# A change to a kernel

A Trainium2 kernel in Tile. Each change is traced through the code before it is run; then its result is given, and at the end why.

## The inputs

From the reference program:

~~~python
D_MODEL = 1024
BATCH = 1
SEQ = 2048
DEPTH = 1
DEC_BATCH = 8
DEC_SEQ = 4
PAST_LEN = 4096
PAGE_SIZE = 128
D_MIX = D_MODEL
N_HEADS_ATT = 8
HEAD_DIM = 64
D_ATT = N_HEADS_ATT * HEAD_DIM
N_GROUPS_SGU = 8
SGU_GROUP_DIM = 64
D_SGU = N_GROUPS_SGU * SGU_GROUP_DIM
CHUNK = 128
BRANCHES = ((128, 1), (512, 4), (2048, 16))
WINDOW = max(w for w, _ in BRANCHES)
Q_BLOCK = 128
N_BUCKETS = 32
MAX_DISTANCE = WINDOW
D_FF = -(-8 * D_MODEL // (3 * 256)) * 256
D_IN = 3 * D_ATT + 2 * D_SGU
EPS = 1e-6
NEG_INF = -1e30
kernel_name = "hymba_dilated_sgu_decoder_step"
_drawn_inputs = setup_inputs
def setup_inputs(seed: int = 0) -> dict:
    key = jax.random.key(seed)
    ks = jax.random.split(key, 20)
    wb = min(WINDOW, PAST_LEN)
    f32 = jnp.float32
    nrm = lambda k, shape: jax.random.normal(k, shape, dtype=f32)
    return {
        "x_prompt": nrm(ks[0], (BATCH, SEQ, D_MODEL)),
        "x_sample": nrm(ks[1], (DEC_BATCH, DEC_SEQ, D_MODEL)),
        "cache_k_win": nrm(ks[2], (DEPTH, DEC_BATCH, wb, N_HEADS_ATT, HEAD_DIM)),
        "cache_v_win": nrm(ks[3], (DEPTH, DEC_BATCH, wb, N_HEADS_ATT, HEAD_DIM)),
        "norm1_g": 1.0 + 0.02 * nrm(ks[4], (DEPTH, D_MODEL)),
        "w_in": nrm(ks[5], (DEPTH, D_MODEL, D_IN)) * D_MODEL ** -0.5,
        "sgu_ln_g": 1.0 + 0.02 * nrm(ks[6], (DEPTH, D_SGU)),
        "sgu_ln_b": 0.02 * nrm(ks[7], (DEPTH, D_SGU)),
        "sgu_w": nrm(ks[8], (DEPTH, N_GROUPS_SGU, CHUNK, CHUNK)) * CHUNK ** -0.5,
        "sgu_b": 1.0 + 0.02 * nrm(ks[9], (DEPTH, N_GROUPS_SGU, CHUNK)),
        "w_out": nrm(ks[10], (DEPTH, D_MIX, D_MODEL)) * D_MIX ** -0.5,
        "norm2_g": 1.0 + 0.02 * nrm(ks[11], (DEPTH, D_MODEL)),
        "w_gate": nrm(ks[12], (DEPTH, D_MODEL, D_FF)) * D_MODEL ** -0.5,
        "w_up": nrm(ks[13], (DEPTH, D_MODEL, D_FF)) * D_MODEL ** -0.5,
        "w_down": nrm(ks[14], (DEPTH, D_FF, D_MODEL)) * D_FF ** -0.5,
        "rel_bias": 0.5 * nrm(ks[15], (N_BUCKETS, N_HEADS_ATT)),
        "final_g": 1.0 + 0.02 * nrm(ks[16], (D_MODEL,)),
    }
def setup_inputs(seed=0):
    import zlib
    import numpy as np
    out = dict(_drawn_inputs(seed))
    spreads = {}
    factors = {'norm1_g': 2.871,
     'sgu_ln_g': 2.743,
     'sgu_ln_b': 2.849,
     'sgu_b': 4.716,
     'norm2_g': 4.571,
     'final_g': 2.854}
    for name, (base, spread) in spreads.items():
        noise = np.random.default_rng([zlib.crc32(name.encode()), seed]).standard_normal(out[name].shape)
        drawn = base * np.exp(spread * noise) if base else spread * noise
        out[name] = jnp.asarray(drawn.astype(out[name].dtype))
    for name, factor in factors.items():
        out[name] = (out[name] * factor).astype(out[name].dtype)
    return out
~~~

## The kernel

This version passes the check below. Parts that the changes do not touch are left out, as marked.

~~~python
import math
from contextlib import ExitStack
import numpy as np
import concourse.bass as bass
import concourse.tile as tile
from concourse import mybir
from concourse._compat import with_exitstack
from concourse.masks import make_identity
F32 = mybir.dt.float32
F32R = mybir.dt.float32r
AF = mybir.ActivationFunctionType
OP = mybir.AluOpType
AX = mybir.AxisListType
ET = mybir.EngineType
PSUM = bass.MemoryType.PSUM
DRAM = bass.MemoryType.DRAM
P = 128
T = 2048
NT = T // P
D = 1024
KD = D // P
H = 8
C = 64
DA = 512
FF = 2816
NF = FF // P
NJ = 10
SB = 8
ST = 4
SR = SB * ST
WB = 2048
EPS = 1e-6
# ... lines 33 to 38 stand in the diff
    PHASES = ("early", "exp", "low", "scores", "turn", "mid", "values", "out", "misc", "store")
    def __init__(self):
        self.events = []
        self.n = 0
    def at(self, step, phase, fn, *args):
        self.events.append((step, self.PHASES.index(phase), self.n, fn, args))
        self.n += 1
    def run(self, end):
        now = sorted((v for v in self.events if v[0] < end), key=lambda v: v[:3])
        self.events = [v for v in self.events if v[0] >= end]
        for v in now:
            v[3](*v[4])
@with_exitstack
def hymba_step(ctx: ExitStack, tc: tile.TileContext, A: dict, O: dict):
    nc = tc.nc
    sync, act, dve, pool, pe = nc.sync, nc.scalar, nc.vector, nc.gpsimd, nc.tensor
    consts = ctx.enter_context(tc.tile_pool(name="consts", bufs=1))
    psum = ctx.enter_context(tc.tile_pool(name="psum", bufs=2, space=PSUM))
    dram = ctx.enter_context(tc.tile_pool(name="dram", bufs=1, space=DRAM))
# ... lines 58 to 60 left out
    turn = [0, 0, 0, 0]
# ... lines 62 to 66 left out
        return psum.tile([P, 512], F32, name="ps_%s%d" % ("ttoo"[which], which), tag="b%d" % which, bufs=1)
    def ps_m(which=None):
        if which is None:
            turn[3] = which = (turn[3] + 1) % 4
        return pool_["pm"].tile([P, 512], F32, name="ps_m%d" % which, tag="m%d" % which, bufs=1)
    def ps_o():
        turn[1] ^= 1
        return bank(2 + turn[1])
    def ps_t(which=None):
        if which is None:
            turn[0] = (turn[0] + 1) % len(ring)
            which = ring[turn[0]]
        return bank(which)
    def ps_a():
        turn[2] = (turn[2] + 1) % 3
# ... lines 82 to 90 left out
    zs_d = dram.tile([3, SR, DA], F32, name="zs_d")
# ... lines 92 to 96 left out
    ident = consts.tile([P, P], F32, name="ident")
# ... lines 98 to 101 left out
    def small(tag, width, bufs, rows=P):
        return consts.tile([P, width], F32, name=tag, tag=tag, bufs=bufs)[:rows]
    def split_sb(hi, lo, src, eng_hi=None, eng_lo=None):
# ... lines 105 to 127 left out
        for src, dst, b, q in pieces[:n]:
# ... lines 129 to 132 left out
    at = plan.at
    ctx.enter_context(tc.manual_schedule(engines={ET.PE, ET.DVE, ET.Activation, ET.Pool, ET.SP}))
    rp = right.enter_context(tc.tile_pool(name="rp", bufs=1, side="right"))
    def zn_tile():
        return rp.tile([P, 512], F32, name="zn", tag="zn", bufs=3)
    def pair_tile(dtype=F32R):
        return rp.tile([P, 2, 512], dtype, name="pair", tag="pair", bufs=2)
    def wide_tile(name):
        return rp.tile([P, 4, 512], F32R, name=name, tag="wide", bufs=2)
    def raw_tile():
        return rp.tile([P, 512], F32, name="raw", tag="raw", bufs=RAW)
    RAW = 3
# ... lines 145 to 147 left out
    gp = gate_stack.enter_context(tc.tile_pool(name="gp", bufs=1, side="right"))
    sp = left.enter_context(tc.tile_pool(name="sp", bufs=1))
    def big_raw():
        return gp.tile([P, KD, P], F32, name="xr", tag="xr", bufs=3)
    def quad_tile():
        return gp.tile([P, 4, DA], F32, name="un", tag="un", bufs=2)
    xT = {}
# ... lines 155 to 161 left out
        xT[t] = (xh, xl)
    ORDER = ("qkugv", "ugqkv")
    COL = {"q": 0, "k": DA, "v": 2 * DA, "u": 3 * DA, "g": 4 * DA}
    W = {}
    def w_load(n):
        half, ki, k = n // (5 * KD), n // KD % 5, n % KD
        c0 = COL[ORDER[half][ki]]
# ... lines 169 to 193 left out
        act.activation(x, x, AF.Square, accum_out=ss[:, t:t + 1])
# ... lines 195 to 224 left out
    xs = consts.tile([P, KD, 2 * SR], F32R, name="xs", tag="cats").rearrange("p k (a b) -> p k a b", a=2)
# ... lines 226 to 241 left out
    un, vn, outs = {}, {}, {}
# ... lines 243 to 265 left out
        act.activation(z, ps, AF.Copy, scale=(rstdn if key == "q" else rstd)[:, t:t + 1])
    def transposed(which, key, t):
        z = zn[key, t]
        pt = zn[which, t] = ps_t()
# ... lines 270 to 272 left out
        pt = zn[which, t]
# ... lines 274 to 304 left out
        act.activation(src, src, AF.Copy, scale=r)
# ... lines 306 to 312 left out
    def gate_split(t):
        if t % 4 == 0:
            vn[t // 4] = (wide_tile("vnh"), wide_tile("vnl"))
        vh, vl = vn[t // 4]
# ... lines 317 to 321 left out
    def gates(g, g2):
        zn["gate", g, g2] = pt = ps_t()
        vh, vl = vn[g]
# ... lines 325 to 329 left out
    def gates_u(g, g2):
        pt = zn.pop(("gate", g, g2))
        for e in range(2):
            gg = g2 * 2 + e
            u = un[g].rearrange("p n (g c) -> p n g c", g=H)[:, :, gg, :]
            dve.scalar_tensor_tensor(u, pt[:, e * 256:(e + 1) * 256].rearrange("p (n c) -> p n c", n=4),
                                     sgb[:, gg:gg + 1], u, op0=OP.add, op1=OP.mult)
    def gated(g, ct):
        pt = zn["so", g, ct] = ps_t()
        for n in range(4):
            pe.transpose(pt[:, n * P:(n + 1) * P], un[g][:, n, ct * P:(ct + 1) * P], ident)
    def gated_copy(g, ct):
        pt = zn["so", g, ct]
        zn["so", g, ct] = so = gp.tile([P, 512], F32, name="so", tag="so", bufs=2)
        act.activation(so, pt, AF.Copy)
    def store_gated(g, ct):
        sync.dma_start(cat_d[ct * P:(ct + 1) * P, g * 512:(g + 1) * 512], zn.pop(("so", g, ct)))
    def sample_rows(kind, ps):
# ... lines 348 to 353 left out
        act.activation(t_, ps[SR:2 * SR, :], AF.Copy, scale=sc[SR:2 * SR])
        dve.scalar_tensor_tensor(z, ps[0:SR, :], sc[0:SR], t_, op0=OP.mult, op1=OP.add)
# ... lines 356 to 358 left out
    def sample_store(kind):
        z = zn["s", kind]
        sync.dma_start(zs_d["qkv".index(kind)], z)
        if kind != "q":
            sync.dma_start(dap(O[kind + "s"], (WB - ST) * DA, [[WB * DA, SB], [DA, ST], [1, DA]]), z)
    def sample_gate():
        z = zn["s", "g"]
        sync.dma_start(O["sv"], z)
        pg = ps_t()
        for gg in range(H):
            cs = slice(gg * C, (gg + 1) * C)
            pe.matmul(pg[0:SR, cs], wbd[:, gg, :], z[:, cs], start=True, stop=True)
        for gg in range(H):
            cs = slice(gg * C, (gg + 1) * C)
# ... lines 373 to 379 stand in the diff
        sync.dma_start(rb[0:32, :], A["rel_bias"])
        tb["12"] = big_raw().rearrange("p a b -> p (a b)")
        sync.dma_start(tb["12"][0:33, 0:768], A["oh12"])
        sync.dma_start(tb["12"][0:33, 768:1024], A["oh3"])
    def table(c0, n, dst):
        pt = ps_t()
        pe.matmul(pt[0:H, 0:n], rb, tb["12"][0:33, c0:c0 + n], start=True, stop=True)
        l_ = zn_tile()[0:H, 0:n]
        act.activation(l_, pt[0:H, 0:n], AF.Copy, scale=-1.0)
        sync.dma_start(dst, l_)
    def table_spread(m):
        if m < RUN:
            sync.dma_start(b_d.rearrange("h (r m) c -> m h r c", m=RUN)[m][:, :, 0:640],
                           dap(l12_d, 127 - m * NT, [[768, H], [-1, NT], [1, 640]]))
# ... lines 394 to 514 stand in the diff
    def sample_out_c(b):
        unit["ao"] = ao = zn_tile()[0:ST]
        act.activation(ao, unit["pa"][0:ST, :], AF.Copy)
# ... lines 518 to 524 stand in the diff
    def x_half_split(t, z):
        ks = slice(z * 4, z * 4 + 4)
        xh, xl = xT[t]
        split_sb(xh[:, ks], xl[:, ks], xT.pop((t, z)), eng_lo=pool if t else dve)
    B0 = 240
    w_first = [wide_tile("w0"), wide_tile("w1")]
    first = [("w", 0), ("x", 0, 0), ("w", 1), ("w", 2), ("w", 3), ("x", 1, 0), ("x", 2, 0), ("w", 4), ("x", 0, 1), ("w", 5), ("x", 1, 1),
             ("w", 6), ("x", 2, 1), ("w", 7), ("x", 3, 0), ("x", 3, 1)]
    act.activation(small("rs_v", 1, 4), ident[:, 0:1], AF.Copy)
    for n in range(len(first) + 4):
        if n >= 4:
            (w_split if first[n - 4][0] == "w" else x_half_split)(*first[n - 4][1:])
        if n < len(first):
            if first[n][0] == "w":
                k = first[n][1]
                W[k, "r"] = w_first[k // 4][:, k % 4].bitcast(F32)
                sync.dma_start(W[k, "r"], A["w_in"][k * P:(k + 1) * P, 0:512])
            else:
                x_half(*first[n][1:])
    for n in range(KD, 2 * 5 * KD):
        need = n // KD * 24 + n % KD
        at(need - 9, "misc", w_load, n)
        at(need - 6, "early", w_high, n)
        at(need - 6, "mid", w_low, n)
    for t, s0, s1 in ((4, -1, 1), (5, -1, 2), (6, 3, 7), (7, 4, 9)):
# ... lines 550 to 552 left out
        s0 = 105 + 4 * j if j < 3 else 117 + 3 * (j - 3) if j < 6 else 127 + 3 * (j - 6)
# ... lines 554 to 556 left out
    for t, (a, b) in enumerate(n1):
        at(a, "misc", norm1_load, t)
        at(b, "misc", norm1_square, t)
    for s0, a, b in ((7, 0, 3), (13, 3, 6), (18, 6, 8), (46, 8, 16)):
        at(s0, "early", norm1_scale, a, b)
    at(9, "misc", sample_load)
    at(14, "out", sample_split)
    at(32, "misc", gate_loads)
    for b in range(SB):
        at(34 + b, "misc", gate_diagonal, b)
    at(43, "out", gate_masks)
    at(44, "misc", gate_weights)
    at(46, "misc", table_loads)
    at(50, "turn", table, 0, 512, l12_d[:, 0:512])
    at(51, "turn", table, 512, 256, l12_d[:, 512:768])
    at(52, "turn", table, 768, 256, l3_d)
    at(53, "misc", sample_table_load)
# ... lines 574 to 580 stand in the diff
            for gi, tiles in enumerate(GROUPS):
                start = ((half * 5 + ki) * 3 + gi) * 8
                for k in range(KD):
                    if start == 0:
                        for j in range(3):
                            n = 3 * k + j
                            at(k, "values", products, half, ki, gi, n // 12 * 4 + n % 4, n % 12 // 4)
                    else:
                        at(start + k, "values", products, half, ki, gi, k)
                e0 = start + (8 if start else 10)
                last = e0 == 240
                key = (half, ki, gi)
                third = half and ki > 1 and len(tiles) == 3
                for j, tj in enumerate(tiles):
                    t = half * 8 + tj
                    e, ph = e0 + 2 * j, "out"
                    if last:
                        e, ph = e0, "early"
                    elif third:
                        e, ph = (e0 + 2 * j + 2, "out") if j < 2 else (e0, "early")
                    ps = lambda key=key, j=j: outs[key][j]
# ... lines 602 to 605 left out
                    if kind in "qk":
                        which = "qk".index(kind)
                        at(e + 1, "turn", transposed, which, kind, t)
                        if kind == "k":
                            at(e + 1, "store", store_rows, kind, t)
                        at(e + 2, "early", transposed_split, which, t)
                        at(e + 3, "store", store_transposed, which, t)
                    elif kind == "v":
                        at(e + 1, "turn", value_split, t)
                        at(e + 1, "store", store_rows, kind, t)
                        at(e + 2, "store", store_values, t)
                    else:
                        layer_norm(e + 1, t, lambda t=t: zn["g", t], P)
                        f = e + 4 + (4 if tj in (4, 5) else 0)
                        at(f, "turn", gate_split, t)
                        if tj % 4 == 3:
                            g = t // 4
                            for x in range(4):
                                y = f + (2, 3, 5, 6)[x]
                                at(y, "turn", gates, g, x)
                                at(y + 1, "early", gates_u, g, x)
                            for x in range(4):
                                at(f + 8 + x, "turn", gated, g, x)
                                at(f + 9 + x, "early", gated_copy, g, x)
                                at(f + 9 + x, "store", store_gated, g, x)
                if half == 0 and gi == 2:
                    at(e0 + 5, "early", lambda key=key, kind=kind: sample_rows(kind, outs[key][2]))
                    if kind in "qkv":
                        at(e0 + 7, "store", sample_store, kind)
                    elif kind == "g":
# ... lines 636 to 680 stand in the diff
    hev_stack = ExitStack()
    hev = hev_stack.enter_context(tc.tile_pool(name="hev", bufs=1, side="right", reuse_waits="tile"))
    def hsmall(tag, width, bufs, rows=P):
        return ro.tile([P, width], F32, name=tag, tag=tag, bufs=bufs)[:rows]
    def row_tile(name):
        return ro.tile([P, D], F32, name=name, tag="row", bufs=2)
    heads, loads, sts, fs, obs, o3s = {}, {}, {}, {}, {}, {}
    def value_tile(n):
        if n % 4 == 1:
            return hev.tile([P, NT, 2 * C], F32R, name="ve", tag="v", bufs=1)
        return hv.tile([P, NT, 2 * C], F32R, name="v", tag="v", bufs=3)
    def load_head(h):
        d = heads[h] = {}
        qk = hev if h % 2 == 0 else hod
        for nm, w_, parts in (("qh", 0, (0, 0)), ("k", 1, (0, 1)), ("ql", 0, (1, 1))):
            t_ = d[nm] = qk.tile([P, T], F32R, name=nm, tag="qk", bufs=3)
            sync.dma_start(t_.bitcast(F32), dap(qk_d, ((w_ * 2 + parts[0]) * DA + h * C) * T,
                                                [[T, C], [(parts[1] - parts[0]) * DA * T, 2], [1, T]]))
            yield
        b_ = d["b"] = row_tile("b")
        d["b3"] = b_[:, 640:768]
        sync.dma_start(b_[:, 0:768], b_d[h])
        yield
        if h == 0:
            t_ = d["vb"] = value_tile(2 * h + 1)
            for n0, n1 in ((0, 10), (10, NT)):
                sync.dma_start(t_[:, n0:n1].bitcast(F32), dap(v_d, n0 * P * H * 2 * C, [[H * 2 * C, P], [P * H * 2 * C, n1 - n0], [1, 2 * C]]))
                yield
        t_ = d["vp"] = value_tile(2 * h)
        R = H * 2 * C
        for m in range(RUN):
            sync.dma_start(t_[m::RUN].bitcast(F32), dap(v_d, m * R + h * 2 * C, [[P * R, NT], [RUN * R, NT], [1, 2 * C]]))
        yield
        if h > 0:
            t_ = d["vb"] = value_tile(2 * h + 1)
            sync.dma_start(t_.bitcast(F32), dap(v_d, h * 2 * C, [[H * 2 * C, P], [P * H * 2 * C, NT], [1, 2 * C]]))
            yield
    def order_bias(h):
        d = heads[h]
        d["b12"] = t_ = (hev if h % 2 == 0 else hod).tile([P, 640], F32, name="bp", tag="bp", bufs=1)
# ... lines 721 to 729 left out
    def band_scores(it):
# ... lines 731 to 736 left out
        c0 = 512 - n1 * P
# ... lines 738 to 745 left out
    def band_bias(it):
        d, st, n, s, c0, w = (it[x] for x in ("d", "st", "n", "s", "c0", "w"))
        it["e"] = e = ap_.tile([P, 640], F32, name="e", tag="e", bufs=4)
        dve.tensor_tensor_reduce(e[:, 0:w], s[:, c0:c0 + w], d["b12"][:, 640 - w:640], 1.0, BIG,
                                 OP.add, OP.min, st[:, 0, n:n + 1])
    def band_exp(it):
        e, st, n, w = it["e"], it["st"], it["n"], it["w"]
        act.activation(e[:, 0:w], e[:, 0:w], AF.Exp, bias=st[:, 0, n:n + 1], scale=-1.0,
                       accum_out=st[:, 2, n:n + 1])
    def turn_group(it, tiles, slots):
        grp, m = it["grp"], len(tiles)
        pt = ps_a()
# ... lines 758 to 777 left out
        for lo, p, hi in it["lo"]:
            dve.tensor_sub(lo, p, hi.bitcast(F32))
    def band_values(it, part):
# ... lines 781 to 784 left out
        order = [i for i in (4, 3, 5, 2, 6, 1, 7, 0) if 4 * G - 4 + i >= 0]
# ... lines 786 to 810 left out
        dve.tensor_tensor(e, s.rearrange("p (a b) -> p a b", a=4), d["b3"].unsqueeze(1).broadcast_to([P, 4, P]), op=OP.add)
        m = st[:, 4, r4 * 4:r4 * 4 + 4]
        dve.tensor_reduce(m, e, axis=AX.X, op=OP.min)
# ... lines 814 to 820 left out
        pt = ps_a()
# ... lines 822 to 855 left out
    class Weights:
        def __init__(self, stats, n0=0, n1=NT):
            self.h, self.t, self.n0, self.n, self.eng = stats.h, stats.st[:, :, n0:n1], n0, n1 - n0, stats.eng
        def small(self, tag, n):
            return hsmall(tag, n * NT, 2)[:, 0:n * self.n].rearrange("p (a t) -> p a t", a=n)
# ... lines 861 to 883 left out
        def turn(self, place=None):
            self.p = pt = (place or ps_a)()
            pe.transpose(pt[0:2 * self.n, 0:P], self.w.rearrange("p a t -> p (a t)"), ident)
        def store(self, place=None):
# ... lines 888 to 901 left out
    def merge(h, ch, eng, part=None):
# ... lines 903 to 934 left out
        pt = ps_t()
# ... lines 936 to 949 left out
    def bias(it):
# ... lines 951 to 979 left out
        s0 = B0 + (h - 1) * NI
# ... lines 981 to 1000 left out
        s0 = B0 + (h + 1) * NI
# ... lines 1002 to 1060 left out
    lo = low.enter_context(tc.tile_pool(name="lo", bufs=1, reuse_waits="tile"))
    hod = left.enter_context(tc.tile_pool(name="hod", bufs=1, reuse_waits="tile"))
    hv = left.enter_context(tc.tile_pool(name="hv", bufs=1, reuse_waits="tile"))
# ... lines 1064 to 1076 left out
        t_ = rp.tile([P, 2, 1024], F32R, name=name, tag="wide", bufs=2)
# ... lines 1078 to 1150 left out
        for y0, y1, src in ((a, min(m, b), cl[:, a:min(m, b)].bitcast(F32)), (m, b, x)):
# ... lines 1152 to 1167 left out
    def out_end(B, i, half, ps):
        hs = slice(half * 512, (half + 1) * 512)
# ... lines 1170 to 1204 left out
    class Operands:
        def __init__(self, B, i):
# ... lines 1207 to 1209 left out
            for kk in range(2):
                pt = ps_t()
                for k in range(4):
                    c0 = (kk * 4 + k) * P
# ... lines 1214 to 1222 left out
        def first(self):
            hi, lo_ = self.to
# ... lines 1225 to 1233 left out
        def second(self):
            hi, lo_ = self.to
            split_sb(hi[:, 3:5], lo_[:, 3:5], self.sums[0])
            act.activation(hi[:, 1:3], self.pts[1], AF.Copy)
        def third(self):
            hi, lo_ = self.to
            split_sb(hi[:, 5:7], lo_[:, 5:7], self.sums[1], eng_lo=dve)
        def last(self):
            hi, lo_ = self.to
            dve.tensor_sub(lo_[:, 1:3], self.pts[1], hi[:, 1:3].bitcast(F32))
    def place_staged(B):
        for z, eng in enumerate((act, dve)):
            src = B.staged[z].rearrange("p (m i c) -> p i m c", m=28, i=B.nt)
# ... lines 1247 to 1279 left out
    QUARTERS = (("w_gate", 0), ("w_up", 0), ("w_up", 1), ("w_gate", 1))
    RAW_OF = {0: 0, 6: 2, 2: 3}
    def load_source(f, j):
        ab.setdefault(f, {})[j] = w_ = fraw()
        if j in RAW_OF:
            src, kh = QUARTERS[RAW_OF[j]]
# ... lines 1286 to 1288 left out
    def load_quarter(f, q):
        src, kh = QUARTERS[q]
# ... lines 1291 to 1293 left out
    def sums(f, j):
        d, eng = ab[f], dve
# ... lines 1296 to 1313 left out
    def low_half(f, j, eng=None):
        hi, lo_ = ops[f, j]
# ... lines 1316 to 1343 left out
        (b11, b12), (b21, b22) = ((w[:, f, 0], w[:, f, 1]) for f in range(2))
# ... lines 1345 to 1352 left out
        elif y in (6, 11):
# ... lines 1354 to 1357 left out
    def product(B, u, q):
# ... lines 1359 to 1397 left out
        elif q == 6:
# ... lines 1399 to 1409 left out
            if f < 2 * NJ and b == B.nt:
                c0 = B.b0 * 64
# ... lines 1412 to 1416 left out
    def hidden(B, u, zz, c):
# ... lines 1418 to 1427 left out
        else:
            dve.tensor_mul(g, g, c)
            g3 = g.rearrange("p (i w) -> p i w", w=B.w)
            hi, lo_ = (v[:, a * P:b * P].rearrange("p (i z c) -> p i z c", z=2, c=64)[:, :, zz] for v in (hh, hl))
            act.activation(hi, g3[:, :, 0:64], AF.Copy)
            lows = [(lo_, g3[:, :, 0:64], hi.bitcast(F32))]
        if B.last:
            hi, lo_ = (hs_[:, v * SR:(v + 1) * SR].rearrange("p (z i c) -> p z i c", z=2, i=B.nt)[:, zz, a:b] for v in range(2))
# ... lines 1436 to 1457 left out
    def first_downs(B, i0, i1, h):
        halves = [(i, half, ps) for i in (i0, i1) for half, ps in ((0, ps_o()), (1, ps_m()))]
        for z in range(FC):
            dh, dl = wd[z]
            hh, hl, _ = h[z]
# ... lines 1463 to 1490 left out
    class Down:
# ... lines 1492 to 1494 left out
        def at(self, n):
            return n // NS, n % NS // NJ, n % NJ
# ... lines 1497 to 1507 left out
        def load(self, n):
# ... lines 1509 to 1511 left out
            for key, y, q in (((("a11", 0, 0),), (("a21", 0, 1), ("a12", 1, 0)), (("a22", 1, 1),)) + ((),) * 4)[s]:
                self.a[key, j] = t_ = self.p2.tile([P, 512], F32, name=key, tag=key, bufs=NJ)
# ... lines 1514 to 1608 left out
        def run(self):
            self.queue = {}
            for n in range(2 * NS - TAIL):
# ... lines 1612 to 1622 left out
                wide = not (hv and s == 6)
                m = j // 2 if wide else j
                if n >= NJ and m < 4 and not (wide and j % 2):
                    phv, ps_, _ = self.at(n - j - 1)
# ... lines 1627 to 1726 left out
        at(L + (s - 11 if s < 4 else s - 10), "misc", split_wo, B, 0, s, lambda s: op_tile())
# ... lines 1728 to 1773 left out
    def second_phase(B, order, after=None):
# ... lines 1775 to 1784 left out
        later(1, norm2_slot, B, len(order), order, ahead=True)
# ... lines 1786 to 1842 left out
    def next_block(B, downs, finals):
        n = len(B.rows)
        order = [n - 1] * B.last + list(range(B.nt))
        B.banks = {i: y for y, i in enumerate(order)}
        B.place()
        tiles = [i for i in order if B.rows[i] == P]
# ... lines 1849 to 1877 left out
    for bi, B in enumerate(blocks):
# ... lines 1879 to 1886 left out
        units = [dict(f=0, a=0, b=part), dict(f=0, a=part, b=B.nt)] + [dict(f=f, a=0, b=B.nt) for f in range(1, NF)]
# ... lines 1888 to 1931 left out
        else:
            last = ([4] if nb.last else []) + [i for i in rows if not (nb.last and i == 4)]
            downs = [lambda B=B, pair=pair: first_downs(B, last[0], last[1], pair)]
            downs += [lambda B=B, pair=pair, i=i, p_=p_: down_unit(B, i, pair, p_) for i, p_ in zip(last[2:], (ps_t, ps_o) * 2)]
# ... lines 1936 to 1941 left out
def _by_residue(a, axis, back=False):
    s = a.shape
    two = (NT, RUN) if back else (RUN, NT)
    a = a.reshape(s[:axis] + (s[axis] // P,) + two + s[axis + 1:])
    return np.ascontiguousarray(np.swapaxes(a, axis + 1, axis + 2)).reshape(s)
def _by_slice(w):
    w = w.reshape(2, KD // 2, P, NF, P).transpose(3, 0, 2, 1, 4)
    return np.ascontiguousarray(w).reshape(NF, 2, P, KD // 2 * P)
def _bucket(dist):
    me = 16
    df = np.maximum(dist, 1).astype(np.float32)
    large = me + (np.log(df / np.float32(me)) / np.float32(math.log(2048 / me)) * np.float32(16)).astype(np.int32)
    return np.where(dist < me, dist, np.minimum(large, 31))
def _count(d, branches):
    n = np.zeros(d.shape, np.int64)
# ... lines 1957 to 1959 left out
def _onehot(d, branches):
    n = _count(d, branches)
    out = np.zeros((33,) + d.shape, np.float32)
    bk = _bucket(np.maximum(d, 0))
    for i in range(32):
        out[i] = (bk == i) & (n > 0)
    out[32] = np.where(n > 0, np.log(np.maximum(n, 1)), -1e30)
    return out
def _shape_constants():
    b12 = ((128, 1), (512, 4))
# ... lines 1970 to 1993 stand in the diff
    f = {k: np.asarray(v) for k, v in inp.items()}
    x = _by_residue(f["x_prompt"].reshape(T, D), 0)
    a = {
        "x_prompt": x,
        "x_promptT": x.T,
        "x_sample": f["x_sample"].reshape(SR, D),
        "x_sampleT": f["x_sample"].reshape(SR, D).T,
        "cache_k": f["cache_k_win"].reshape(SB, WB, DA),
        "cache_v": f["cache_v_win"].reshape(SB, WB, DA),
        "norm1_c": f["norm1_g"].reshape(KD, P).T,
# ... lines 2004 to 2007 left out
        "sgu_wsT": f["sgu_w"][0][:, :ST, :ST].transpose(2, 0, 1),
        "sgu_bT": _by_residue(f["sgu_b"][0].T, 0),
        "w_out": f["w_out"][0],
        "norm2_r": f["norm2_g"].reshape(1, D),
# ... lines 2012 to 2015 left out
        "final_g": f["final_g"].reshape(1, D),
    }
    a.update(_shape_constants())
    return {k: np.ascontiguousarray(v) for k, v in a.items()}
def kernel(**inputs):
# ... lines 2021 to 2023 left out
    arrays, A, O = {}, {}, {}
    for name, a in _arrays(inputs).items():
        arrays[f"in_{name}_dram"] = a
        A[name] = nc.dram_tensor(f"in_{name}_dram", a.shape, mybir.dt.from_np(a.dtype), kind="ExternalInput").ap()
    for name, shape in _OUT.items():
        O[name] = nc.dram_tensor(f"out_{name}_dram", shape, F32, kind="ExternalOutput").ap()
# ... lines 2030 to 2037 left out
~~~

## The check

Each version is built for the chip and then run in the instruction-level simulator with its race detector on. The run must end, and the outputs must be finite and agree with the reference within bounds. A version can fail by a data race, a semaphore race, a deadlock, NaN or inf, wrong values, a read of memory that it has not written, or a refusal by the build. The simulator fills memory that was never written with NaN and refuses most reads of bytes that still belong to an earlier tile. Tile gives a tile its slot at its first write; tiles of one tag take their slots in the order in which the code first writes them, while other ready work may be reordered; a deadlock over slots is found when the kernel is built.

## Change 1, to the kernel above

~~~diff
--- before.py
+++ after.py
@@ -33,6 +33,10 @@
 BIG = 3.0e38
 SL = 352
 RUN = P // NT
+NFAR = 6
+NEAR = 6
+NEW = 7
+NU = 8
 def dap(t, offset, pattern):
     return bass.AP(tensor=t.tensor, offset=t.offset + offset, ap=pattern)
 class Plan:
@@ -373,7 +377,7 @@
             dve.scalar_tensor_tensor(vns[:, cs], pg[0:SR, cs], sgbs[:, gg:gg + 1], vns[:, cs], op0=OP.add, op1=OP.mult)
         sync.dma_start(cs_d[:, DA:D], vns)
     rb = gp.tile([33, H], F32, name="rb")
-    bias_s = gp.tile([P, 3, 1, ST * H], F32, name="bias_s")
+    bias_s = gp.tile([P, NU, ST, H], F32, name="bias_s")
     tb = {}
     def table_loads():
         dve.memset(rb, 1.0)
@@ -394,121 +398,150 @@
         else:
             sync.dma_start(b_d[:, :, 640:768], dap(l3_d, 127, [[256, H], [-1, P], [1, P]]))
     def sample_table_load():
-        tb["s"] = [big_raw().rearrange("p (a b) t -> p a b t", a=2)[0:33] for _ in range(2)]
-        for a in range(3):
-            sync.dma_start(tb["s"][a // 2][:, a % 2], A["ohs"][:, a * ST:(a + 1) * ST, :])
+        tb["s"] = [big_raw()[0:33] for _ in range(2)]
+        for a in range(2):
+            n = min(KD, NFAR + 2 * ST - a * KD)
+            sync.dma_start(tb["s"][a][:, 0:n], A["ohs"][:, a * KD:a * KD + n, :])
     def sample_table():
         pt = ps_t()
-        for a in range(3):
-            for t in range(ST):
-                i = a * ST + t
-                pe.matmul(pt[:, i * H:(i + 1) * H], tb["s"][a // 2][:, a % 2, t, :], rb, start=True, stop=True)
-        dve.tensor_copy(bias_s.rearrange("p a b c -> p (a b c)"), pt[:, 0:96])
-    NFAR, NMID = 96, 96
-    S = sp.tile([P, 3, SB, ST * H], F32, name="S_s")
-    sel = sp.tile([2 * SR, ST], F32, name="sel")
+        for i in range(NFAR + 2 * ST):
+            n = P if i < NFAR + ST else SR
+            pe.matmul(pt[0:n, i * H:(i + 1) * H], tb["s"][i // KD][:, i % KD, 0:n], rb, start=True, stop=True)
+        far = pt[:, 0:NFAR * H].rearrange("p (y h) -> p y h", h=H).unsqueeze(2).broadcast_to([P, NFAR, ST, H])
+        dve.tensor_add(bias_s[:, 0:NFAR], far, own.unsqueeze(1).unsqueeze(3).broadcast_to([P, NFAR, ST, H]))
+        c0 = NFAR * H
+        dve.tensor_copy(bias_s[:, NEAR].rearrange("p t h -> p (t h)"), pt[:, c0:c0 + SR])
+        dve.tensor_copy(bias_s[0:SR, NEW].rearrange("p t h -> p (t h)"), pt[0:SR, c0 + SR:c0 + 2 * SR])
+    masks = sp.tile([P, 60], F32, name="masks")
+    own, of_b, of_t = masks[:, 0:4], masks[0:SR, 4:12], masks[0:SR, 12:16]
+    of_row, headmask, sel = masks[:, 16:48], masks[0:2 * SR, 48:56], masks[0:2 * SR, 56:60]
+    S = sp.tile([P, NFAR, SB, H], F32, name="S_far")
+    S_near = sp.tile([P, SB, ST, H], F32, name="S_near")
+    S_new = sp.tile([SR, ST, H], F32, name="S_new")
+    KV, QV, PR = 5, 3, 3
     unit = {}
-    def unit_load(key, src, zi, u, b, t):
-        if u == 2 and zi == 1:
-            x = sp.tile([P, DA], F32, name="kn", tag="kn", bufs=2)
+    def pr_tile(name, dtype=F32):
+        return sp.tile([P, DA], dtype, name=name, tag="pr", bufs=PR)
+    def qv_tile(name, dtype=F32):
+        return sp.tile([P, DA], dtype, name=name, tag="qv", bufs=QV)
+    def unit_load(zi, b, y, i=0):
+        src = A["cache_k" if zi == 1 else "cache_v"]
+        if zi == 2 and y != NEW:
+            if i % 32 == 0:
+                unit["xs"] = rp.tile([P, 4, 512], F32, name="vx", tag="wide", bufs=2)
+                unit["hs"] = wide_tile("vh")
+            x = unit["xs"][:, i % 4]
+        elif y == NEAR:
+            x = sp.tile([P, DA], F32, name="kn", tag="kn", bufs=1)
         else:
-            x = sp.tile([P, DA], F32, name="kv", tag="kv", bufs=6)
+            x = sp.tile([P, DA], F32, name="kv", tag="kv", bufs=KV)
+        unit[zi, b, y] = x
         base = b * WB * DA
-        if u == 0:
-            n = NFAR + ST
-            sync.dma_start(x[0:NFAR], dap(src, base + t * DA, [[16 * DA, NFAR], [1, DA]]))
-            sync.dma_start(x[NFAR:n], zs_d[zi, b * ST:(b + 1) * ST, :])
-        elif u == 1:
-            n = NMID
-            sync.dma_start(x[0:n], dap(src, base + (1536 + t) * DA, [[4 * DA, n], [1, DA]]))
+        if y == NEW:
+            for z in range(zi):
+                sync.dma_start(x[z * SR:(z + 1) * SR], zs_d[zi])
+        elif y < 3:
+            for z in range(2):
+                sync.dma_start(x[z * 64:(z + 1) * 64], dap(src, base + (y * 512 + z * 256) * DA, [[16 * DA, 16], [DA, ST], [1, DA]]))
         else:
-            n = P
-            sync.dma_start(x, dap(src, base + 1920 * DA, [[DA, P], [1, DA]]))
-        unit[key] = (x, n)
+            sync.dma_start(x, dap(src, base + (1536 + (y - 3) * P) * DA, [[DA, P], [1, DA]]))
     def query_load(b, t):
-        unit["q", b, t] = q = sp.tile([P, DA], F32, name="qb", tag="qv", bufs=4)
-        act.dma_start(q, dap(zs_d, (b * ST + t) * DA, [[0, P], [1, DA]]))
-    def key_unit(b, t, u, eng):
-        x, n = unit["k", b, 2] if u == 2 else unit.pop(("k", b, t, u))
-        q = unit["q", b, t]
-        pr = sp.tile([P, DA], F32, name="pr", tag="pr", bufs=5)
+        unit["q", b, t] = q = qv_tile("qb")
+        if b == SB:
+            sync.dma_start(q[0:SR], dap(zs_d, t * DA, [[ST * DA, SB], [0, ST], [1, DA]]))
+        elif t == ST:
+            sync.dma_start(q, dap(zs_d, b * ST * DA, [[0, P // ST], [DA, ST], [1, DA]]))
+        else:
+            sync.dma_start(q, dap(zs_d, (b * ST + t) * DA, [[0, P], [1, DA]]))
+    def key_unit(b, y, t, eng):
+        n = SR if y == NEW else P
+        x, q = unit[1, b, y], unit["q", b, t]
+        unit["pr", b, y, t] = pr = pr_tile("pr")
         eng.tensor_mul(pr[0:n], x[0:n], q[0:n])
-        unit["pr", b, t, u] = (pr, n)
-    def key_sum(b, t, u):
-        pr, n = unit.pop(("pr", b, t, u))
-        dve.reduce_sum(S[0:n, u, b, t * H:(t + 1) * H], pr[0:n].rearrange("p (h c) -> p h c", h=H), axis=AX.X)
+    def key_sum(b, y, t):
+        pr = unit.pop(("pr", b, y, t))
+        n = SR if y == NEW else P
+        out = S_new[:, t] if y == NEW else S_near[:, b, t] if y == NEAR else S[:, y, b]
+        dve.reduce_sum(out, pr[0:n].rearrange("p (h c) -> p h c", h=H), axis=AX.X)
     def sample_start():
-        dve.memset(S, 0.0)
-        sync.dma_start(sel, A["sel"])
-    def values_start():
-        unit["z0"] = z0 = sp.tile([P, 2, ST, 2, ST, H], F32R, name="z0", tag="kn", bufs=2)
-        dve.memset(z0.bitcast(F32), 0.0)
-    def head_mask():
-        unit["hm"] = sp.tile([P, DA], F32, name="hm", tag="kn", bufs=2)[0:2 * SR]
-        sync.dma_start(unit["hm"], A["headmask"])
-    def sample_bias(bg):
-        x = S[:, :, bg * 4:bg * 4 + 4]
-        dve.tensor_add(x, x, bias_s.broadcast_to([P, 3, 4, ST * H]))
+        sync.dma_start(masks, A["masks"])
+    def sample_bias(b):
+        if b % 4 == 0:
+            unit["X"] = sp.tile([P, NU * 4 * 2 * SR], F32, name="X_s", tag="X", bufs=1)[:, 0:7 * P + ST]
+        x = unit["X"][:, 0:7 * P].rearrange("p (y b t h) -> p y b t h", y=7, b=4, t=ST)
+        dve.tensor_add(x[:, 0:NFAR, b % 4], S[:, :, b].unsqueeze(2).broadcast_to([P, NFAR, ST, H]), bias_s[:, 0:NFAR])
+        dve.tensor_add(x[:, NEAR, b % 4], S_near[:, b], bias_s[:, NEAR])
+    def new_bias():
+        dve.tensor_add(S_new, S_new, bias_s[0:SR, NEW])
+    def new_spread(bg):
+        unit["sx"] = x = sp.tile([SR, 4, SR], F32, name="sx", tag="sx", bufs=1)
+        dve.tensor_mul(x, S_new.rearrange("p t h -> p (t h)").unsqueeze(1).broadcast_to([SR, 4, SR]),
+                       of_b[:, bg * 4:bg * 4 + 4].unsqueeze(2).broadcast_to([SR, 4, SR]))
     def softmax_a(bg):
-        pt = ps_t()
-        for u in range(3):
-            pe.transpose(pt[:, u * P:(u + 1) * P], S[:, u, bg * 4:bg * 4 + 4, :].rearrange("p b t -> p (b t)"), ident)
-        nm = small("nm", 3, 2)
-        pp = S[:, :, bg * 4:bg * 4 + 4, :].rearrange("p u b t -> p u (b t)")
-        dve.tensor_reduce(nm[:, 0:1], pt[:, 0:3 * P], axis=AX.X, op=OP.max)
-        dve.tensor_scalar(nm[:, 1:2], nm[:, 0:1], -1.0, None, op0=OP.mult)
-        unit["p", bg] = (pp, nm, pt)
+        x = unit["X"]
+        p0, p1 = ps_t(), ps_t()
+        for y in range(7):
+            pe.transpose((p0, p1)[y // 4][:, y % 4 * P:(y % 4 + 1) * P], x[:, y * P:(y + 1) * P], ident)
+        pe.matmul(p1[:, 3 * P:3 * P + ST], unit["sx"].rearrange("p b c -> p (b c)"), of_t, start=True, stop=True)
+        nm = small("nm", 4, 2)
+        dve.tensor_reduce(nm[:, 0:1], p0, axis=AX.X, op=OP.max)
+        dve.tensor_reduce(nm[:, 1:2], p1[:, 0:3 * P + ST], axis=AX.X, op=OP.max)
+        dve.tensor_scalar(nm[:, 2:3], nm[:, 0:1], nm[:, 1:2], -1.0, op0=OP.max, op1=OP.mult)
+        unit["p", bg] = (x, nm, p0, p1)
     def softmax_e(bg):
-        pp, nm, pt = unit["p", bg]
-        act.activation(pp, pt[:, 0:3 * P].rearrange("p (u t) -> p u t", u=3), AF.Exp, bias=nm[:, 1:2], accum_out=nm[:, 2:3])
+        x, nm, p0, p1 = unit["p", bg]
+        act.activation(x[:, 0:512], p0, AF.Exp, bias=nm[:, 2:3], accum_out=nm[:, 3:4])
+        act.activation(x[:, 512:], p1[:, 0:3 * P + ST], AF.Exp, bias=nm[:, 2:3], accum_out=nm[:, 0:1])
     def softmax_b(bg):
-        pp, nm, _ = unit["p", bg]
-        dve.reciprocal(nm[:, 2:3], nm[:, 2:3])
-        dve.tensor_scalar(pp, pp, nm[:, 2:3], None, op0=OP.mult)
+        x, nm = unit["p", bg][:2]
+        dve.tensor_scalar(nm[:, 3:4], nm[:, 3:4], nm[:, 0:1], None, op0=OP.add)
+        dve.reciprocal(nm[:, 3:4], nm[:, 3:4])
+        dve.tensor_scalar(x, x, nm[:, 3:4], None, op0=OP.mult)
+        unit["px"] = px = sp.tile([P, 2 * SB, ST], F32, name="px", tag="px", bufs=1)
+        dve.tensor_mul(px, x[:, 7 * P:].unsqueeze(1).broadcast_to([P, 2 * SB, ST]),
+                       of_row[:, bg * 2 * SB:(bg + 1) * 2 * SB].unsqueeze(2).broadcast_to([P, 2 * SB, ST]))
     def softmax_c(bg):
-        pp, _, _ = unit.pop(("p", bg))
-        pt = ps_t()
-        for u in range(3):
-            pe.transpose(pt[:, u * P:(u + 1) * P], pp[:, u], ident)
-        unit["pT", bg] = pT = sp.tile([P, 3, 4, ST, H], F32, name="pT", tag="pT", bufs=1)
-        act.activation(pT.rearrange("p u b t h -> p (u b t h)"), pt[:, 0:3 * P], AF.Copy)
-    def probabilities(b):
-        pT = unit["pT", b // 4]
-        bi = b % 4
-        z0 = unit["z0"]
-        for u in range(2):
-            hi = bass.AP(tensor=z0.tensor, offset=z0.offset + u * ST * 2 * SR, ap=[list(z0.ap[0]), [2 * SR + H, ST], [1, H]])
-            lo = bass.AP(tensor=z0.tensor, offset=z0.offset + u * ST * 2 * SR + SR, ap=[list(z0.ap[0]), [2 * SR + H, ST], [1, H]])
-            dve.tensor_copy(hi, pT[:, u, bi])
-            dve.tensor_sub(lo, pT[:, u, bi], hi.bitcast(F32))
-    def near_probabilities(b):
-        pT = unit["pT", b // 4]
-        bi = b % 4
-        unit["z1"] = z1 = sp.tile([P, 2, ST * H], F32R, name="z1", tag="z1", bufs=1)
-        src = pT[:, 2, bi].rearrange("p t h -> p (t h)")
-        dve.tensor_copy(z1[:, 0, :], src)
-        dve.tensor_sub(z1[:, 1, :], src, z1[:, 0, :].bitcast(F32))
-    def value_unit_split(b, i, u, t):
-        x, n = unit.pop(("v", b, i))
-        vh = sp.tile([P, DA], F32R, name="vh", tag="qv", bufs=4)
-        act.activation(vh[0:n], x[0:n], AF.Copy)
-        unit["vs", b, i] = (vh, x, n)
-    def value_unit_low(b, i, u, t):
-        vh, x, n = unit["vs", b, i]
-        vl = sp.tile([P, DA], F32R, name="vl", tag="pr", bufs=5)
-        (pool if i % 2 else dve).tensor_sub(vl[0:n], x[0:n], vh[0:n].bitcast(F32))
-        unit["vs", b, i] = (vh, vl, n)
-    def value_unit(b, i, u, t):
-        vh, vl, n = unit.pop(("vs", b, i))
+        x = unit.pop(("p", bg))[0]
+        p0, p1 = unit["pp"] = ps_t(), ps_t()
+        for y in range(7):
+            pe.transpose((p0, p1)[y // 4][:, y % 4 * P:(y % 4 + 1) * P], x[:, y * P:(y + 1) * P], ident)
+        pe.transpose(p1[0:2 * SR, 3 * P:4 * P], unit["px"].rearrange("p b t -> p (b t)"), ident)
+        unit["zz"] = z = sp.tile([P, NU, 4, 2, SR], F32R, name="zz", tag="X", bufs=1)
+        for a, n, y0, y1, pt in PARTS(p0, p1):
+            act.activation(z[0:n, y0:y1, :, 0], pt, AF.Copy)
+    def PARTS(p0, p1):
+        for n, y0, y1, pt in ((P, 0, 4, p0), (P, 4, 7, p1[:, 0:3 * P]), (2 * SR, 7, 8, p1[0:2 * SR, 3 * P:4 * P])):
+            yield 0, n, y0, y1, pt.rearrange("p (y b c) -> p y b c", b=4, c=SR)
+    def softmax_d(bg):
+        z = unit["zz"]
+        for a, n, y0, y1, pt in PARTS(*unit["pp"]):
+            dve.tensor_sub(z[0:n, y0:y1, :, 1], pt, z[0:n, y0:y1, :, 0].bitcast(F32))
+    def new_values():
+        x = unit.pop((2, 0, NEW))
+        unit["vn"] = v = sp.tile([2 * SR, DA], F32R, name="vnew")
+        act.activation(v, x[0:2 * SR], AF.Copy)
+        dve.tensor_sub(v[SR:2 * SR], x[SR:2 * SR], v[SR:2 * SR].bitcast(F32))
+    def value_high(b, y, i):
+        unit["vh", b, y] = vh = unit["hs"][:, i % 2]
+        act.activation(vh, unit[2, b, y], AF.Copy)
+    def value_low(b, y, i, eng):
+        unit["vl", b, y] = vl = unit["hs"][:, 2 + i % 2]
+        eng.tensor_sub(vl, unit.pop((2, b, y)), unit["vh", b, y].bitcast(F32))
+    def value_unit(b, y, i):
+        n = 2 * SR if y == NEW else P
         if i == 0:
             unit["po"] = ps_t(1)
         po = unit["po"]
-        lt = unit["z1"].rearrange("p l t -> p (l t)") if u == 2 else unit["z0"][:, u, t].rearrange("p l t h -> p (l t h)")
-        pe.matmul(po[0:2 * SR], lt[0:n], vh[0:n], start=(i == 0), stop=False)
-        pe.matmul(po[0:2 * SR], lt[0:n], vl[0:n], start=False, stop=(i == 8))
+        lt = unit["zz"][0:n, y, b % 4].rearrange("p z c -> p (z c)")
+        if y == NEW:
+            pe.matmul(po[0:2 * SR], lt, unit["vn"], start=False, stop=True)
+            return
+        pe.matmul(po[0:2 * SR], lt, unit.pop(("vh", b, y)), start=(i == 0), stop=False)
+        pe.matmul(po[0:2 * SR], lt, unit.pop(("vl", b, y)), start=False, stop=False)
     def sample_out_a():
-        unit["om"] = om = sp.tile([P, DA], F32, name="om", tag="pr", bufs=5)[0:2 * SR]
-        dve.tensor_mul(om, unit["po"][0:2 * SR], unit["hm"])
+        unit["om"] = om = pr_tile("om")[0:2 * SR]
+        dve.tensor_mul(om.rearrange("p (h c) -> p h c", h=H), unit["po"][0:2 * SR].rearrange("p (h c) -> p h c", h=H),
+                       headmask.unsqueeze(2).broadcast_to([2 * SR, H, C]))
     def sample_out_b():
         unit["pa"] = pa = ps_t()
         pe.matmul(pa[0:ST, :], sel, unit["om"], start=True, stop=True)
@@ -518,7 +551,7 @@
         sync.dma_start(cs_d[b * ST:(b + 1) * ST, 0:DA], unit["ao"])
     sync.dma_start(g1c, A["norm1_c"])
     def x_half(t, z):
-        xT[t, z] = r = sp.tile([P, DA], F32, name="kv", tag="kv", bufs=6).rearrange("p (k t) -> p k t", k=4)
+        xT[t, z] = r = sp.tile([P, DA], F32, name="kv", tag="kv", bufs=KV).rearrange("p (k t) -> p k t", k=4)
         if z == 0:
             xT[t] = (xp.tile([P, KD, P], F32R, name="xh", tag="xh"), xp.tile([P, KD, P], F32R, name="xl", tag="xl"))
         sync.dma_start(r, A["x_promptT"][z * 512:(z + 1) * 512, t * P:(t + 1) * P].rearrange("(k p) t -> p k t", p=P))
@@ -574,7 +607,7 @@
     for m in range(RUN + 1):
         at(186 + 2 * m, "misc", table_spread, m)
     at(60, "turn", sample_table)
-    for s0, r in ((165, [0]), (168, [0, 3]), (B0, [0, 1])):
+    for s0, r in ((126, [0]), (161, [0, 1]), (183, [0, 3]), (B0, [0, 1])):
         at(s0, "early", lambda r=r: ring.__setitem__(slice(None), r))
     for half in range(2):
         for ki, kind in enumerate(ORDER[half]):
@@ -636,45 +669,53 @@
                         layer_norm(e0 + 7, "s", lambda: zn["s", "g"], SR)
                         at(e0 + 11, "turn", sample_gate)
     at(40, "misc", sample_start)
-    key_units = [(0, t, u) for t in range(ST) for u in (1, 2)] + [(0, t, 0) for t in range(ST)]
-    key_units += [(b, t, u) for b in range(1, SB) for t in range(ST) for u in range(3)]
-    key_steps = [46 + 5 * i // 4 for i in range(8)] + [60, 61, 61, 62] + [63 + int(i / 1.7) for i in range(17)]
-    key_steps += [73 + int(i / 1.2) for i in range(12)] + [83 + int(i / 0.4) for i in range(11)] + [111 + int(i / 0.95) for i in range(32)]
-    key_steps += [145 + int(i / 0.7) for i in range(12)]
-    assert len(key_steps) == len(key_units)
-    for i, (b, t, u) in enumerate(key_units):
-        s0 = key_steps[i]
-        if u == (0 if b else 1):
+    of_one = [(y, ST) for y in range(NFAR)] + [(NEAR, t) for t in range(ST)]
+    units = [(b, y, t) for b in range(SB) for y, t in of_one]
+    units[20:20] = [(SB, NEW, t) for t in range(ST)]
+    unit_steps, x = [], 46.0
+    while len(unit_steps) < len(units):
+        unit_steps.append(int(x))
+        x += 1.0 if x < 82 else 2.2 if x < 110 else 1.0 if x < 120 else 1.7 if x < 150 else 2.0
+    for s0, (b, y, t) in zip(unit_steps, units):
+        if y == NEW:
             if t == 0:
-                at(s0 - 2, "misc", unit_load, ("k", b, 2), A["cache_k"], 1, 2, b, 0)
-            at(s0 - 2, "misc", query_load, b, t)
-        if u < 2:
-            at(s0 - 4, "misc", unit_load, ("k", b, t, u), A["cache_k"], 1, u, b, t)
-        at(s0, "out", key_unit, b, t, u, pool if u == 1 or u == 2 and not 83 <= s0 < 111 and s0 < 150 else dve)
-        at(s0 + 2, "out", key_sum, b, t, u)
-    at(128, "early", sample_bias, 0)
-    at(185, "early", sample_bias, 1)
-    at(152, "out", values_start)
-    at(164, "misc", head_mask)
-    V0 = 166
+                at(s0 - 4, "misc", lambda: unit_load(1, SB, NEW))
+        elif t in (0, ST):
+            at(s0 - 4, "misc", unit_load, 1, b, y)
+        if y == 0 or t < ST:
+            at(s0 - 3, "misc", query_load, b, t)
+        at(s0, "out", key_unit, b, y, t, dve)
+        at(s0 + 2, "out", key_sum, b, y, t)
+        if b < SB and y == NEAR and t == ST - 1:
+            at(max(s0 + 3, 160 + b if b > 3 else 62), "out", sample_bias, b)
+        if b == SB and t == ST - 1:
+            at(s0 + 3, "out", new_bias)
+            at(s0 + 4, "out", new_spread, 0)
+    assert unit_steps[43] < 112 and unit_steps[83] < 168
+    at(130, "misc", unit_load, 2, 0, NEW)
+    at(132, "out", new_values)
     for bg in range(2):
-        s0 = (V0 - 8, V0 + 23)[bg]
+        s0 = (116, 173)[bg]
         at(s0, "turn", softmax_a, bg)
         at(s0 + 1, "early", softmax_e, bg)
         at(s0 + 2, "mid", softmax_b, bg)
-        at(s0 + (5 if bg else 4), "turn", softmax_c, bg)
+        at(s0 + (4, 7)[bg], "turn", softmax_c, bg)
+        at(s0 + (5, 8)[bg], "early", softmax_d, bg)
+    at(124, "out", new_spread, 1)
+    order = [NEAR] + list(range(NFAR)) + [NEW]
     for b in range(SB):
-        s0 = V0 + 9 * b
-        at(s0 - 3, "misc", near_probabilities, b)
-        at(s0 + 1, "early", probabilities, b)
-        for i, (u, t) in enumerate([(2, 0)] + [(u, t) for u in range(2) for t in range(ST)]):
-            at(s0 + i - 6, "misc", unit_load, ("v", b, i), A["cache_v"], 2, u, b, t)
-            at(s0 + i - 2, "out", value_unit_split, b, i, u, t)
-            at(s0 + i - 1, "mid", value_unit_low, b, i, u, t)
-            at(s0 + i + 1, "out", value_unit, b, i, u, t)
-        at(s0 + 10, "early", sample_out_a)
-        at(s0 + 11, "turn", sample_out_b)
-        at(s0 + 12, "early", sample_out_c, b)
+        v0, wide, pace = (127.0, 7.8, 1.0) if b < 4 else (189.0, 12.2, 1.5)
+        for i, y in enumerate(order):
+            s0 = int(v0 + wide * (b % 4) + pace * min(i, 6))
+            if y != NEW:
+                k = b * 7 + i
+                at(s0 - 4, "store", unit_load, 2, b, y, b // 4 * 32 + k % 28)
+                at(s0 - 1, "early", value_high, b, y, k % 28)
+                at(s0 - 1, "mid", value_low, b, y, k % 28, pool if i % 2 else dve)
+            at(s0, "out", value_unit, b, y, i)
+        at(s0 + 1, "early", sample_out_a)
+        at(s0 + 2, "turn", sample_out_b)
+        at(s0 + 3, "early", sample_out_c, b)
     plan.run(190)
     gate_stack.close()
     ro = right.enter_context(tc.tile_pool(name="ro", bufs=1, side="right", reuse_waits="tile"))
@@ -1970,24 +2011,30 @@
     b3 = ((2048, 16),)
     oh12 = _onehot(639 - np.arange(768), b12)
     oh3 = _onehot((127 - np.arange(256)) * 16, b3)
-    ohs = np.zeros((33, 3, ST, P), np.float32)
-    ohs[32] = -1e30
+    ohs = np.zeros((33, NFAR + 2 * ST, P), np.float32)
+    p, r = np.arange(P), np.arange(SR)
+    for y in range(NFAR):
+        key = 512 * y + 16 * (p // ST) + p % ST if y < 3 else 1536 + 128 * (y - 3) + p
+        ohs[:, y] = _onehot(2048 + p % ST - key, b12 + b3)
     for t in range(ST):
-        pos = 2048 + t
-        idx = [np.concatenate([16 * np.arange(96) + t, 2048 + np.arange(4)]),
-               1536 + 4 * np.arange(96) + t, 1920 + np.arange(128)]
-        for u in range(3):
-            ohs[:, u, t, :len(idx[u])] = _onehot(pos - idx[u], b12 + b3)
+        ohs[:, NFAR + t] = _onehot(2048 + t - (1920 + p), b12 + b3)
+        ohs[:, NFAR + ST + t, 0:SR] = _onehot(t - r % ST, b12 + b3)
+    rr = np.arange(2 * SR)
+    masks = np.zeros((P, 60), np.float32)
+    masks[:, 0:4] = np.where(p[:, None] % ST == np.arange(ST)[None, :], 0.0, -1e30)
+    masks[0:SR, 4:12] = r[:, None] // ST == np.arange(SB)[None, :]
+    masks[0:SR, 12:16] = r[:, None] % ST == np.arange(ST)[None, :]
+    for bg in range(2):
+        masks[:, 16 + bg * 2 * SB:32 + bg * 2 * SB] = bg * 4 + p[:, None] // SR == np.arange(2 * SB)[None, :] % SB
+    masks[0:2 * SR, 48:56] = rr[:, None] % H == np.arange(H)[None, :]
+    masks[0:2 * SR, 56:60] = rr[:, None] % SR // H == np.arange(ST)[None, :]
     s = np.arange(P)
     causal = (s[:, None] <= s[None, :]).astype(np.float32)
     r = np.arange(SR)
     causal_s = ((r[:, None] // ST == r[None, :] // ST) & (r[:, None] <= r[None, :])).astype(np.float32)
-    rr = np.arange(2 * SR)
-    headmask = np.repeat((rr[:, None] % H == np.arange(H)[None, :]).astype(np.float32), C, axis=1)
-    sel = ((rr[:, None] % SR) // H == np.arange(ST)[None, :]).astype(np.float32)
     causal = _by_residue(_by_residue(causal, 0), 1)
-    return {"oh12": oh12, "oh3": oh3, "ohs": ohs.reshape(33, 12, P), "causal": causal, "causal_s": causal_s,
-            "headmask": headmask, "sel": sel}
+    return {"oh12": oh12, "oh3": oh3, "ohs": ohs, "causal": causal, "causal_s": causal_s,
+            "masks": masks}
 _OUT = {"yp": (T, D), "ys": (SR, D), "kp": (T, DA), "vp": (T, DA), "ks": (SB, WB, DA), "vs": (SB, WB, DA),
         "sv": (SR, DA)}
 def _arrays(inp):
~~~

### Trace

**Step 1. The hunks.**
- Constants NFAR, NEAR, NEW, NU.
- `bias_s` becomes `[P, 8, 4, 8]`; `ohs` becomes 14 blocks in two `xr` tiles.
- A `masks` tile replaces `sel` and `headmask`. S splits into `S`, `S_near`, `S_new`.
- Tags: `kv` 6→5, `qv` 4→3, `pr` 5→3, `kn` 2→1; new `X` (shared with `zz`), `sx`, `px`, `vnew`. Sample values now take both `wide` slots of `rp`.
- The softmax uses two `ps_t` banks. The ring settings change to 126, 161, 183, B0.
- The unit schedule and the host constants are rewritten.

**Step 2. Key layout against host tables.** For `y < 3`, half z loads positions `y*512 + z*256 + 16*(0..15) + 0..3` into rows 64z to 64z+63. The host has `512*y + 16*(p//ST) + p%ST`; p=64 gives 512y+256, which agrees. For y=3..5 the keys are 1536 to 1919, and NEAR starts at 1920. Query (b, ST) puts row p%4 in partition p, so one product serves all four t, and `own` adds -1e30 where p%4 differs from t. A dilation of 4 or 16 needs that same residue, so no key is lost. NEW: query (SB, t) puts row b*4+t in partitions 4b..4b+3, the rows `zs_d[1]` has for batch b.

**Step 3. Are all bytes written before reads?** `ohs`: a=0 loads 8 blocks, a=1 loads min(8, 6)=6; i=13 reads tile 1, block 5. The new blocks use only 0:32 columns. X holds 900 columns: 896 from seven `sample_bias` blocks, and the last four are first written by `softmax_e`, `x[:, 512:]` being 388 wide like `p1[:, 0:388]`. `zz` block 7 is written on rows 0:64 only, and `value_unit` reads `[0:n]` with n=64. `masks` loads at step 40, before `sample_table` at 60. No unwritten read appears.

**Step 4. New-token arithmetic.** `sx` is `[32, 4*32]`, and the product with `of_t` gives out[(b,c),t'] = S_new[b*4+t', c]. Masked entries are -1e30·0 = 0, so no inf arises. `of_row` selects `bg*4 + p//32 == bb%8` over 16 values, so the transposed `px` has two copies of 32 rows. Those match `vnew`, high in 0:32 and low in 32:64. The `zz` columns are (z, c), so `sel` with `rr % 32 // 8` sums both halves.

**Step 5. Operand legality.** `sample_table` adds PSUM `far` to SBUF `own`; `sample_out_a` multiplies PSUM `po` by SBUF `headmask`; `softmax_d` subtracts SBUF from PSUM. Each has one PSUM tensor, within the Trainium skill's PSUM limit for VectorE. Pool gets only SBUF in `value_low`. The matmul into `p1[:, 384:388]` starts a group in a bank holding finished transposes: only bits are cleared, and nothing there accumulates later.

**Step 6. Small tags.** Can `qv` with 3 stall? Query i loads at s0-3 "misc", after unit i-3 "out", and the far query's last use (y=5) is "out" of the step whose "misc" loads the fourth query. It holds. `pr` with 3: `key_sum` i and unit i+2 share a step, and the sum is registered first. `kv` with 5: load at s0-4 "misc", after the unit four back; x halves are split four entries after their load.

**Step 7. Readiness of `zs_d`.** q is stored at 24+7=31, first query at 43. k is stored at 48+7=55, the new-key load is at 62. v is stored at 127, its load is at 130.

**Step 8. `X` and `zz` on one slot.** `X` group 0 is last read by the transposes at 120, which precede `zz`'s first write. `zz` is read until b=3's NEW unit: int(127+23.4+6)=156. The next X is written at 164 or later. Group 1's `zz` comes at 180, its reads at 189 to 234.

**Step 9. `wide`, two slots.** Half 0's gates end at 108; `xs` loads at 123. `gate_split(8)` comes at 156 "turn" (e=152, f=156), while the last value unit reads `hs` at 156 "out". Is that a cycle? The `vnl` write waits for PE's 156 "out" product, whose operands were split at 155 and whose preceding PE work needs weights split six steps earlier. PE does not wait for that write, so this is a stall. Second use: load at 185, while `vn[3]`'s last gate is at 180. `xs[i%4]` and `hs[i%2]` are each reused after their earlier read.

**Step 10. Banks.** `po` is bank 1 from 127; the ring is `[0]` from 126 to 161, and b=3's `sample_out_a` is at 157. From 183 the ring is `[0, 3]`, and `po` returns at 189. Does `sample_out_b` clash? It takes bank 0 and is read one step later.

Two banks at once need care. At 116 no other `ps_t` user exists: half 0's last `gated` is at 113 and v uses none. At 173, `gated(2, 1)` (tj=3: e=160, f=164, f+8+1) takes one bank first, so `p1` wants that same bank. DVE's reduce of `p1` then waits for `gated_copy` on ACT at 174 "early", registered before `softmax_e`. An ACT operation in between that awaits DVE work issued after the reduce would close a cycle. The layer norm of tile 15 runs from 171 to 173; its inner steps are left out.

At 180, `gates(3, 3)` takes a bank read by `gates_u` on DVE at 181 "early". `p1` waits for it, and so do ACT's copies. `gates_u` precedes `softmax_d` in DVE order, and no printed DVE work between depends on the blocked ACT copies. That closes as a stall.

**Step 11. Space.** Per partition in `sp`, about 14.75 KiB leaves (kv, kn, qv, pr, pT, S, z1), and about 13.6 KiB arrives (X 8, vnew 2, S parts 2.6, the rest 1). `gp` grows by 640 bytes. No visible overflow.

**Step 12. Weighing.** No certain fault stands. The riskiest access is the `p1` bank at 173, whose wait is met by `at(f + 9 + x, "early", gated_copy, g, x)` on ACT, unless hidden layer-norm lines close a cycle. Second is the `wide` handover at 156. The forecast is a pass, with deadlock as the main alternative.

Verdict before the run: it passes the check (chance of passing: 73 in 100).

### Result

The version passed the check. It also gave the right result on a Trainium2 chip.

## Why change 1 passed

A near version deadlocked:

~~~text
DeadlockException: Deadlock detected!
Tile ps_t0_3935 (needed by I-3937, InstMatmult from kernel.py::483) is waiting for a slot of tag 'b0' of pool 'psum' (bufs=1); all of that tag's slots are held by ps_t0_3923.
If the tiles on a line above must be live at the same time, raise bufs= for their tag or give some of them another tag.
  line 2078, in kernel: with tile.TileContext(nc) as tc:
~~~

From that version to this one (the hunks that bear on the fault; 5 others are left out):

~~~diff
--- before.py
+++ after.py
@@ -687,29 +688,27 @@
         at(s0 + 2, "out", key_sum, b, y, t)
         if b < SB and y == NEAR and t == ST - 1:
-            at(max(s0 + 3, 160 + b) if b > 3 else s0 + 3, "out", sample_bias, b)
+            at(max(s0 + 3, 160 + b if b > 3 else 62), "out", sample_bias, b)
         if b == SB and t == ST - 1:
             at(s0 + 3, "out", new_bias)
             at(s0 + 4, "out", new_spread, 0)
-    assert unit_steps[43] < 112 and unit_steps[83] < 173
+    assert unit_steps[43] < 112 and unit_steps[83] < 168
     at(130, "misc", unit_load, 2, 0, NEW)
-    at(133, "out", new_values)
+    at(132, "out", new_values)
     for bg in range(2):
-        s0 = (116, 177)[bg]
+        s0 = (116, 173)[bg]
         at(s0, "turn", softmax_a, bg)
         at(s0 + 1, "early", softmax_e, bg)
         at(s0 + 2, "mid", softmax_b, bg)
-        at(s0 + 4, "turn", softmax_c, bg)
-        at(s0 + 5, "mid", softmax_d, bg)
+        at(s0 + (4, 7)[bg], "turn", softmax_c, bg)
+        at(s0 + (5, 8)[bg], "early", softmax_d, bg)
     at(124, "out", new_spread, 1)
     order = [NEAR] + list(range(NFAR)) + [NEW]
     for b in range(SB):
-        v0, pace = (124.0, 1.05) if b < 4 else (189.0, 1.55)
+        v0, wide, pace = (127.0, 7.8, 1.0) if b < 4 else (189.0, 12.2, 1.5)
         for i, y in enumerate(order):
-            s0 = int(v0 + pace * (b % 4 * NU + i))
-            if b == 0 and y == NEW:
-                s0 += 3
+            s0 = int(v0 + wide * (b % 4) + pace * min(i, 6))
             if y != NEW:
                 k = b * 7 + i
-                at(s0 - 3, "store", unit_load, 2, b, y, b // 4 * 32 + k % 28)
+                at(s0 - 4, "store", unit_load, 2, b, y, b // 4 * 32 + k % 28)
                 at(s0 - 1, "early", value_high, b, y, k % 28)
                 at(s0 - 1, "mid", value_low, b, y, k % 28, pool if i % 2 else dve)
~~~

The tight place is `softmax_a(1)`. It takes two `ps_t` banks from a two-bank ring and at once issues `dve.tensor_reduce(nm[:, 0:1], p0, ...)`. If a bank it reuses still awaits a DVE reader scheduled later, that reader stands behind the reduce: the reduce waits for PE, PE for the slot, the slot for that reader. This rule comes from the code's issue order and `bufs=1`.

The near version put it at `(116, 177)[bg]`. At 177 "turn", `gates(3, 1)` and `transposed` for q tile 10 were registered first and took both banks, so `p0` needed the bank of `gates`, whose reader `gates_u` is DVE work at 178 "early". The message shows a `b0` tile held by ps_t0_3923 with I-3937 waiting. The ids fit, likely: six matmuls, one tile and four transposes lie between 3923 and 3935, `p1` is 3936, the first transpose I-3937.

`s0 = (116, 173)[bg]` avoids this. At 173 the other user is `gated(2, 1)`, read by ACT in `gated_copy` at 174 "early", before `softmax_e`. At 180 `softmax_c` follows `gates(3, 3)`, but its own readers there are ACT copies, and the DVE subtraction waits until 181 "early", behind `gates_u`.

The trace in hindsight. The forecast was right. Step 10 decided it: it asked which engine's reader frees the bank and found ACT at 173, and at 180 `gates_u` ahead of `softmax_d`. One of its phrases is false. "It takes bank 0" holds for b<4; from 183 the ring is `[0, 3]`, so later calls may take bank 3. It does not change the outcome. Recounted and right: 113, 123, 156, 173, 180, 234, 14.75 and 13.6 KiB. Step 10 left the layer norm open, and step 12 still counted as a risk the `wide` handover that step 9 had called a stall; the completed build settles both for slot deadlock. Both rested partly on left-out lines.

To carry over. When a step that takes two PSUM banks and reads them at once on DVE is moved in a manual schedule, list the other bank users of that step and check that none of the reused banks waits for a DVE reader issued later.
